# A change to a kernel

A Trainium2 kernel in Tile. Each change is traced through the code before it is run; then its result is given, and at the end why.

## The inputs

From the reference program:

~~~python
D_MODEL = 1024
BATCH = 1
SEQ = 512
DEPTH = 1
CTX_LEN = 256
GRID_W = 64
N_MOD = 6
EPS = 1e-6
MASK_VALUE = -1e30
CONV_W = 512
CONV_K = 3
HG_HEADS = 4
HG_DK = 128
HG_DV = 128
HG_WK = HG_HEADS * HG_DK
HG_WV = HG_HEADS * HG_DV
HG_CHUNK = 64
NA_HEADS = 8
NA_HD = 64
NA_W = NA_HEADS * NA_HD
WIN_R = 8
WIN_C = 16
QB_C = 16
KB_C = WIN_C + QB_C
N_EXPERTS = 16
CAP_FACTOR = 2
F_EXPERT = 2048
IN_WIDTHS = (CONV_W, CONV_W, CONV_W, HG_WK, HG_WV, HG_WK, HG_WK, HG_WV, NA_W, NA_W, NA_W, D_MODEL, D_MODEL, D_MODEL)
N_IN = sum(IN_WIDTHS)
IN_SPLITS = tuple(sum(IN_WIDTHS[:i + 1]) for i in range(len(IN_WIDTHS) - 1))
kernel_name = 'hybrid_conv_hgrn2_natten_ecmoe_dit'
_drawn_inputs = setup_inputs
def setup_inputs(seed: int = 0) -> dict:
    key = jax.random.key(seed)
    ks = jax.random.split(key, 24)
    D = D_MODEL
    def nrm(k, shape, s):
        return jax.random.normal(k, shape, jnp.float32) * s
    return {
        'x': nrm(ks[0], (BATCH, SEQ, D), 1.0),
        'c': nrm(ks[1], (BATCH, D), 1.0),
        'ctx': nrm(ks[2], (BATCH, CTX_LEN, D), 1.0),
        'c_ctx': nrm(ks[3], (D,), 1.0),
        'w_mod': nrm(ks[4], (DEPTH, D, N_MOD * D), 0.5 * D ** -0.5),
        'b_mod': nrm(ks[5], (DEPTH, N_MOD * D), 0.02),
        'norm1': 1.0 + nrm(ks[6], (DEPTH, D), 0.02),
        'w_in': nrm(ks[7], (DEPTH, D, N_IN), D ** -0.5),
        'conv_w': nrm(ks[8], (DEPTH, CONV_K, CONV_W), CONV_K ** -0.5),
        'hg_lb_logits': nrm(ks[9], (DEPTH, 2, HG_WK), 1.0),
        'hg_norm': 1.0 + nrm(ks[10], (DEPTH, HG_DV), 0.02),
        'na_q_norm': 1.0 + nrm(ks[11], (DEPTH, NA_HD), 0.02),
        'na_k_norm': 1.0 + nrm(ks[12], (DEPTH, NA_HD), 0.02),
        'na_rpb': nrm(ks[13], (DEPTH, NA_HEADS, 2 * WIN_R - 1, 2 * WIN_C - 1), 0.02),
        'w_br_a': nrm(ks[14], (DEPTH, CONV_W, D), CONV_W ** -0.5),
        'w_br_b': nrm(ks[15], (DEPTH, HG_WV, D), HG_WV ** -0.5),
        'w_br_c': nrm(ks[16], (DEPTH, NA_W, D), NA_W ** -0.5),
        'w_out': nrm(ks[17], (DEPTH, D, D), D ** -0.5),
        'norm2': 1.0 + nrm(ks[18], (DEPTH, D), 0.02),
        'w_router': nrm(ks[19], (DEPTH, D, N_EXPERTS), D ** -0.5),
        'w_e_gate': nrm(ks[20], (DEPTH, N_EXPERTS, D, F_EXPERT), D ** -0.5),
        'w_e_up': nrm(ks[21], (DEPTH, N_EXPERTS, D, F_EXPERT), D ** -0.5),
        'w_e_down': nrm(ks[22], (DEPTH, N_EXPERTS, F_EXPERT, D), F_EXPERT ** -0.5),
    }
def setup_inputs(seed=0):
    import zlib
    import numpy as np
    out = dict(_drawn_inputs(seed))
    spreads = {}
    factors = {'ctx': 13.239,
     'b_mod': 2.716,
     'norm1': 6.904,
     'hg_norm': 64.0,
     'na_q_norm': 64.0,
     'na_k_norm': 64.0,
     'na_rpb': 64.0,
     'norm2': 50.122,
     'c_ctx': 4.175}
    for name, (base, spread) in spreads.items():
        noise = np.random.default_rng([zlib.crc32(name.encode()), seed]).standard_normal(out[name].shape)
        drawn = base * np.exp(spread * noise) if base else spread * noise
        out[name] = jnp.asarray(drawn.astype(out[name].dtype))
    for name, factor in factors.items():
        out[name] = (out[name] * factor).astype(out[name].dtype)
    return out
~~~

## The kernel

This version passes the check below. Parts that the changes do not touch are left out, as marked.

~~~python
from contextlib import ExitStack
import numpy as np
import concourse.bass as bass
import concourse.tile as tile
from concourse import mybir
from concourse.masks import make_identity
from concourse._compat import with_exitstack
F32 = mybir.dt.float32
F32R = mybir.dt.float32r
U8 = mybir.dt.uint8
U32 = mybir.dt.uint32
AF = mybir.ActivationFunctionType
# ... lines 13 to 15 left out
D = 1024
T = 512
TC = 256
KT = D // 128
HEADS = 4
NAH = 8
NE = 16
# ... lines 23 to 31 left out
NRUN = NE
def chunk_columns():
    off = {}
    o = 0
    for name, w in (("ab", 512), ("ac", 512), ("au", 512), ("hq", 512), ("hi", 512), ("ff", 512), ("fb", 512),
                    ("hg", 512), ("nq", 512), ("nk", 512), ("nv", 512), ("ga", 1024), ("gb", 1024), ("gc", 1024)):
        off[name] = o
        o += w
    blk = lambda n, i: np.arange(off[n] + 128 * i, off[n] + 128 * i + 128)
    seq = []
    seq += [("hi", 0), ("hi", 1), ("hi", 2), ("hi", 3)]
    for h in range(HEADS):
        seq += [("ff", h), ("fb", h), ("hq", h), ("hg", h)]
# ... lines 45 to 52 left out
    return np.concatenate([blk(n, i) for n, i in seq])
def hgrn_masks():
    s, t = np.arange(128)[:, None], np.arange(128)[None]
    out = [((s // (2 * m) == t // (2 * m)) & (s // m != t // m)).astype(np.float32) for m in LEVELS]
    return np.concatenate(out, axis=1)
def bias_index():
    qr, qc = np.divmod(np.arange(128), 16)
    blk, rest = np.divmod(np.arange(256), 64)
    kr, kc = np.divmod(rest, 8)
    idx = np.zeros((128, 3, 256), np.int64)
    for t, cb in ((0, 0), (1, 1), (2, 3)):
        qcol = (cb * 16 + qc)[:, None]
        kcol = (KB0[cb] * 8 + blk * 8 + kc)[None]
        ws = np.clip(qcol - 8, 0, 48)
        ok = (kcol >= ws) & (kcol < ws + 16)
        dr = kr[None] - qr[:, None] + 7
        dc = np.clip(kcol - qcol + 15, 0, 30)
# ... lines 70 to 84 stand in the diff
    f = np.float32
    kt = lambda v: v.reshape(KT, 128).T
    out = {}
    out["x"] = a["x"][0]
    out["ctx"] = a["ctx"][0]
    out["cc"] = np.stack([kt(a["c"][0]), kt(a["c_ctx"])], axis=2)
    out["w_mod"] = a["w_mod"][0]
    out["b_mod"] = a["b_mod"][0]
    lb = a["hg_lb_logits"][0].reshape(2, HEADS, 128).transpose(2, 0, 1).reshape(128, 8)
    cw = a["conv_w"][0].reshape(3, 4, 128).transpose(2, 1, 0).reshape(128, 12)
    out["vecs"] = np.concatenate([kt(a["norm1"][0]), kt(a["norm2"][0]), lb, a["hg_norm"][0][:, None],
                                  np.tile(a["na_q_norm"][0], 2)[:, None], np.tile(a["na_k_norm"][0], 2)[:, None],
                                  cw], axis=1)
    w = a["w_in"][0][:, chunk_columns()]
    out["w_in"] = w.reshape(KT, 128, 34, 256).transpose(2, 1, 0, 3).reshape(34, 128, KT * 256)
    wb = np.stack([a["w_br_a"][0], a["w_br_b"][0], a["w_br_c"][0]])
    out["w_br"] = wb.reshape(3, 4, 128, 8, 128).transpose(3, 2, 0, 1, 4).reshape(8, 128, 12 * 128)
    out["w_out"] = a["w_out"][0].reshape(KT, 128, 4, 256).transpose(2, 1, 0, 3).reshape(4, 128, KT * 256)
    out["w_router"] = a["w_router"][0].reshape(KT, 128, NE).transpose(1, 0, 2).reshape(128, KT * NE)
    rp = np.concatenate([a["na_rpb"][0].reshape(NAH, 15 * 31), np.full((NAH, 1), NEG, f)], axis=1)
    out["bias"] = rp[:, bias_index().reshape(-1)].reshape(NAH, 128, 768)
    out["masks"] = hgrn_masks()
    out["consts"] = constants().reshape(128, -1)
    out["w_gate"] = a["w_e_gate"][0]
    out["w_up"] = a["w_e_up"][0]
    out["w_down"] = a["w_e_down"][0]
    return {k: np.ascontiguousarray(v) for k, v in out.items()}
@with_exitstack
def mixer_moe(ctx: ExitStack, tc: tile.TileContext, a, out, dbg=None):
    nc = tc.nc
    V, S, G, PE, SP = nc.vector, nc.scalar, nc.gpsimd, nc.tensor, nc.sync
    def pool(name, bufs=1, side="left", **k):
        p = tc.tile_pool(name=name, bufs=bufs, side=side, **k)
        return p, p.__enter__()
    psum = ctx.enter_context(tc.tile_pool(name="psum", bufs=1, space=PSUM))
    pbufs = {"pj": 3, "hg": 2, "tp": 1, "acc": 2}
    def bank(tag):
        return psum.tile([128, 512], F32, tag=tag, name=tag, bufs=pbufs[tag])
    per = ctx.enter_context(tc.tile_pool(name="per", bufs=1, side="left"))
    str_ = ctx.enter_context(tc.tile_pool(name="stream", bufs=1, side="left", reuse_waits="tile"))
# ... lines 125 to 128 left out
    def g512(dt=F32):
        return gen.tile([128, 512], dt, tag="g", name="g", bufs=NA_)
    def y512(dt=F32):
        return genb.tile([128, 512], dt, tag="y", name="y", bufs=NY)
    def t16(tag, dt=F32):
        return str_.tile([128, 4096], dt, tag=tag, name=tag, bufs={"A": 2, "W": 3, "C": 1}[tag])
    def small(shape, name, dt=F32):
        return per.tile(shape, dt, name=name)
# ... lines 137 to 142 left out
            while n < len(bg) and (n + 1) * total <= done * len(bg) + 1e-6:
                if bg[n] is not None:
                    bg[n]()
                n += 1
        for f in bg[n:]:
            if f is not None:
                f()
    xt = [[y512() for _ in range(2)] for _ in range(6)]
    def load_x(i):
        src = a["x"][i * 128:(i + 1) * 128] if i < 4 else a["ctx"][(i - 4) * 128:(i - 3) * 128]
        for hf in range(2):
            SP.dma_start(out=xt[i][hf], in_=src[:, hf * 512:(hf + 1) * 512])
    cc = small([128, KT, 2], "cc")
    SP.dma_start(out=cc, in_=a["cc"])
    for i in range(6):
# ... lines 158 to 167 stand in the diff
                                        ap=[[512, 4], [0, 32], [1, 512]]))
        return t
    brow0 = bias_row(0)
    wm0 = []
    def load_mod0(k):
        if k % 2 == 0:
            wmt.append(t16(("A", "A", "C", "W")[k // 2]).rearrange("p (u c) -> p u c", u=2))
        wm = wmt[-1][:, k % 2]
        SP.dma_start(out=wm, in_=a["w_mod"][k * 128:(k + 1) * 128, 0:2048])
        wm0.append(wm)
    wmt = []
    for k in range(8):
        load_mod0(k)
    ident = small([128, 128], "ident")
    make_identity(nc, ident)
    cs = small([128, KT, 32], "cs")
    V.memset(cs, 0.0)
    csg = small([128, KT, 2], "csg")
    S.activation(csg, cc, AF.Sigmoid)
    V.tensor_tensor(cs[:, :, 0:2], cc, csg, op=ALU.mult)
    def rsqrt_newton(v, sd, r, b):
        S.activation(sd, v, AF.Sqrt)
        V.reciprocal(r, sd)
        V.tensor_tensor(b, v, r, op=ALU.mult)
        V.scalar_tensor_tensor(b, b, -0.5, r, op0=ALU.mult, op1=ALU.mult)
        V.scalar_tensor_tensor(r, b, 1.5, r, op0=ALU.add, op1=ALU.mult)
    ssq = small([128, 6, 2], "ssq")
    v1 = small([128, 6], "v1")
    sd1, r1, b1 = small([128, 6], "sd1"), small([128, 6], "r1"), small([128, 6], "b1")
    xT, xcT = [None] * 8, [None] * 4
    def stats(i):
        for hf in range(2):
            dump = g512()
            S.activation(dump, xt[i][hf], AF.Square, accum_out=ssq[:, i, hf:hf + 1])
    def scales(lo, hi):
        sl = slice(lo, hi)
        V.tensor_tensor(v1[:, sl], ssq[:, sl, 0], ssq[:, sl, 1], op=ALU.add)
        V.tensor_scalar(v1[:, sl], v1[:, sl], 1.0 / D, EPS, op0=ALU.mult, op1=ALU.add)
# ... lines 206 to 212 left out
    for hf in range(2):
        for kk in range(4):
            pt = bank("pj")
            for i in range(4):
                PE.transpose(pt[:, 128 * i:128 * i + 128], xt[i][hf][:, 128 * kk:128 * kk + 128], ident)
            t = g512()
            (S.copy if kk % 2 else V.tensor_copy)(t, pt)
            xT[4 * hf + kk] = t
# ... lines 221 to 224 left out
    for hf in range(2):
        for k2 in range(2):
            pt = bank("pj")
# ... lines 228 to 231 left out
            t = g512()
            (S.copy if k2 % 2 else V.tensor_copy)(t, pt)
            xcT[2 * hf + k2] = t
    norm1, norm2 = vecs[:, 0:8], vecs[:, 8:16]
    lbl, hgn, qnw, knw, cw = vecs[:, 16:24], vecs[:, 24:25], vecs[:, 25:26], vecs[:, 26:27], vecs[:, 27:39]
    lbe = small([128, 8], "lbe")
    V.tensor_tensor(lbe, lbl, lbl, op=ALU.subtract)
    S.activation(lbe, lbe, AF.Exp)
    lbr = small([128, 8], "lbr")
    V.reciprocal(lbr, lbe)
    V.tensor_tensor(lbe, lbe, lbr, op=ALU.mult)
    lb = small([128, 8], "lb")
    V.tensor_tensor(lb, lbe, lbe, op=ALU.subtract)
    olb = small([128, 8], "olb")
    V.tensor_scalar(olb, lb, -1.0, 1.0, op0=ALU.mult, op1=ALU.add)
    nolb = small([128, 8], "nolb")
    V.tensor_scalar(nolb, lb, 1.0, None, op0=ALU.subtract)
    qn8 = small([128, 1], "qn8")
    V.tensor_scalar(qn8, qnw, 0.125, None, op0=ALU.mult)
# ... lines 251 to 258 stand in the diff
        pt = bank("tp")
        for i in range(4):
            PE.transpose(pt[:, 128 * i:128 * i + 128], mr[:, 128 * i:128 * i + 128], ident)
        mt = small([128, 4, 4, 2], f"modT{g}")
        V.tensor_copy(mt, pt.rearrange("p (i j x) -> p j i x", i=4, j=4)[:, :, :, 0:2])
        return mt.rearrange("p j i r -> p (j i) r")
    stream = []
    for c in range(22):
        stream.append((a["w_in"][c], 2048))
    c = 22
    for dt in range(KT):
        while 2 * (c - 22) < 3 * dt + 3:
            stream.append((a["w_in"][c], 2048))
            c += 1
        stream.append((a["w_br"][dt], 1536))
    for q in range(4):
        stream.append((a["w_out"][q], 2048))
    raws, parts = {}, {}
    wtiles = []
    def load_item(n):
        if n < len(stream) and n not in raws:
            src, w = stream[n]
            if not wtiles:
                wtiles.append(t16("W").rearrange("p (u c) -> p u c", u=2))
            raws[n] = wtiles[0][:, n % 2]
            SP.dma_start(out=raws[n][:, :w], in_=src)
    def split_item(n):
# ... lines 286 to 288 left out
        def piece(p):
            def f():
                if p == 0:
                    while len(wtiles) < 3:
                        wtiles.append(t16("W", F32R).rearrange("p (u c) -> p u c", u=2))
                    parts[n] = [t[:, n % 2] for t in wtiles[1:]]
                hi, lo = parts[n]
                sl = slice(w * p, w * p + w)
                S.copy(hi[:, sl], raws[n][:, sl])
# ... lines 298 to 300 left out
    pm = bank("acc")
    load_item(0)
    load_item(1)
    for k in range(KT):
        mod_mm(pm, k, [wm0[k][:, 512 * j:512 * j + 512] for j in range(4)])
    mod0 = mod_cols(0, mod_rows(pm, brow0))
    ga1 = small([128, KT, 2], "ga1")
    V.scalar_tensor_tensor(ga1, mod0[:, 8:16], 1.0, norm1.unsqueeze(2).broadcast_to([128, KT, 2]),
                           op0=ALU.add, op1=ALU.mult)
# ... lines 310 to 313 left out
    for k in range(KT):
        V.tensor_scalar(xT[k], xT[k], ga1[:, k, 0:1], mod0[:, k, 0:1], op0=ALU.mult, op1=ALU.add)
        S.copy(hT[0][:, k], xT[k])
# ... lines 317 to 319 left out
    for k in range(KT):
        src = xcT[k // 2][:, 256 * (k % 2):256 * (k % 2) + 256]
        V.tensor_scalar(src, src, ga1[:, k, 1:2], mod0[:, k, 1:2], op0=ALU.mult, op1=ALU.add)
        S.copy(hC[0][:, k], src)
        G.tensor_tensor(hC[1][:, k], src, hC[0][:, k].bitcast(F32), op=ALU.subtract)
    PASSES = ((0, 0), (0, 1), (1, 0))
    def use_item(n, blocks):
# ... lines 327 to 330 left out
        for i, (c, f) in enumerate(flat):
# ... lines 332 to 338 left out
            steps.append((c, g))
# ... lines 340 to 342 left out
    def proj(n, b, evac, with_ctx=False):
        st = {}
        def step(k):
            def f():
                if k == 0:
                    st["l"] = bank("pj")
                    st["c"] = bank("pj") if with_ctx else None
                w = w3(n)
                for p, (wi, xi) in enumerate(PASSES):
                    s0, s1 = (k == 0 and p == 0), (k == KT - 1 and p == 2)
                    wt = w[wi][:, k, 128 * b:128 * b + 128]
                    PE.matmul(st["l"], wt, hT[xi][:, k], start=s0, stop=s1)
                    if with_ctx:
                        PE.matmul(st["c"][:, :256], wt, hC[xi][:, k], start=s0, stop=s1)
# ... lines 357 to 359 left out
        return [(0.97 if with_ctx else 0.65, step(k)) for k in range(KT)]
    slabs, mods = {}, {}
    def load_slab(s):
        if s < 16 and s not in slabs:
            g, k = 1 + s // KT, s % KT
            slabs[s] = [g512() for _ in range(4)]
            for j in range(4):
                SP.dma_start(out=slabs[s][j], in_=a["w_mod"][k * 128:(k + 1) * 128,
                                                            g * 2048 + 512 * j:g * 2048 + 512 * j + 512])
    def mod_step(s):
        def f():
            g, k = 1 + s // KT, s % KT
            if k == 0:
                mods["b"] = bias_row(g)
                mods["p"] = bank("acc")
            for n in range(4):
# ... lines 376 to 393 stand in the diff
        mods["gb2"] = mods["c", 1][:, 8:16, 0]
    masks = small([128, 7, 128], "masks", U8)
    def load_masks():
        mflat = masks.rearrange("p l c -> p (l c)")
        for n in range(2):
            mt_ = g512()
            SP.dma_start(out=mt_[:, :448], in_=a["masks"][:, 448 * n:448 * n + 448])
            G.tensor_copy(mflat[:, 448 * n:448 * n + 448], mt_[:, :448])
        SP.dma_start(out=wr_sb, in_=a["w_router"].rearrange("p (k e) -> p k e", e=NE))
    mod_bg = [mod_step(s) for s in range(8)] + [mod_end(1)] + [mod_step(s) for s in range(8, 16)] + [mod_end(2), mod_5]
    hv_t = per.tile([128, 8, 512], F32, tag="acc", name="hv", bufs=1)
    hv = [hv_t[:, i] for i in range(6)]
    def value_steps(n):
        steps = []
        for i2 in range(3):
            st = {}
            for u in range(2):
                for kh in range(4):
                    def f(i2=i2, u=u, kh=kh, st=st):
                        if u == 0 and kh == 0:
                            st["p"] = bank("pj")
                        w = w3(n)
                        i = 2 * i2 + u
                        src = hT if i < 4 else hC
                        ts = slice(128 * (i % 4), 128 * (i % 4) + 128)
                        for k in (2 * kh, 2 * kh + 1):
                            for p, (wi, xi) in enumerate(PASSES):
                                PE.matmul(st["p"][:, 256 * u:256 * u + 256], src[xi][:, k, ts], w[wi][:, k],
                                          start=(k == 0 and p == 0), stop=(k == KT - 1 and p == 2))
                        if u == 1 and kh == 3:
                            S.copy(hv_t[:, 2 * i2:2 * i2 + 2, 256 * n:256 * n + 256],
                                   st["p"].rearrange("p (u c) -> p u c", u=2))
                    steps.append((0.65, f))
        return steps
    yv = [[None] * 4 for _ in range(3)]
    def split_y(br, i, full):
        hi, lo = y512(F32R), y512(F32R)
        S.copy(hi, full)
        V.tensor_tensor(lo, full, hi.bitcast(F32), op=ALU.subtract)
        yv[br][i] = (hi, lo)
    def rsqrt_steps(st, ss_fn, n, scale):
        def a0():
            pn = ss_fn()
            st["v"], st["r"], st["t"] = g512(), g512(), g512()
            V.tensor_scalar(st["v"][:, :n], pn[:, :n], scale, EPS, op0=ALU.mult, op1=ALU.add)
        def a1():
            r = st["r"][:, :n]
            S.activation(r, st["v"][:, :n], AF.Ln)
            S.activation(r, r, AF.Exp, scale=-0.5)
        def a2():
# ... lines 444 to 446 left out
            V.scalar_tensor_tensor(r, t, 1.5, r, op0=ALU.add, op1=ALU.mult)
# ... lines 448 to 450 left out
    def head_proj(h):
        x = {"K": [], "T0": [], "Q": [], "st": []}
        n0 = 2 + 2 * h
        def ev_f(d):
            def f(pl, pc):
                if d == 0:
                    x["kc"], x["tc"], x["tw"] = g512(), g512(), g512()
                    x["TW"] = [g512(), g512()]
                kc, tcx, tcw = x["kc"], x["tc"], x["tw"]
                li = slice(4 * d + h, 4 * d + h + 1)
                k0, t0 = y512(), y512()
                cs_ = slice(256 * d, 256 * d + 256)
                S.activation(t0, pl, AF.Sigmoid)
                S.activation(tcx[:, cs_], pc[:, :256], AF.Sigmoid)
                V.tensor_scalar(k0, t0, 1.0, nolb[:, li], op0=ALU.subtract, op1=ALU.mult)
                V.tensor_scalar(t0, t0, olb[:, li], lb[:, li], op0=ALU.mult, op1=ALU.add)
                V.tensor_scalar(kc[:, cs_], tcx[:, cs_], 1.0, nolb[:, li], op0=ALU.subtract, op1=ALU.mult)
                V.tensor_scalar(tcx[:, cs_], tcx[:, cs_], olb[:, li], lb[:, li], op0=ALU.mult, op1=ALU.add)
                x["K"].append(k0)
                x["T0"].append(t0)
                src, off, n = tcx, 256 * d, 256
                woff = 256 * d
                for m in LEVELS + (128,):
                    tv = src[:, off:off + n].rearrange("p (b h) -> p b h", h=2)
                    kv = halves(kc, m, 256 * d, 256)[:, :, d, :]
                    G.tensor_tensor(kv, kv, tv[:, :, 1 - d:2 - d].broadcast_to([128, 128 // m, m]), op=ALU.mult)
                    if m < 128:
                        G.tensor_tensor(tcw[:, woff:woff + n // 2], tv[:, :, 0], tv[:, :, 1], op=ALU.mult)
                        src, off, n = tcw, woff, n // 2
                        woff += n
            return f
        def ev_q(pq):
            q = x["q"] = g512()
            S.activation(q, pq, AF.Sigmoid)
            V.tensor_tensor(q, q, pq, op=ALU.mult)
            ks = x["ks"] = g512()
            V.tensor_tensor(ks, x["K"][0], x["K"][1], op=ALU.add)
            for d in range(2):
                qd = g512()
                V.tensor_tensor(qd, q, x["T0"][d], op=ALU.mult)
                x["Q"].append(qd)
        def ev_g(pg):
            gs = x["gs"] = g512()
# ... lines 494 to 498 left out
    def head_steps(h, x):
        hs = slice(128 * h, 128 * h + 128)
        ops = []
        def diag():
            pd = bank("hg")
            for i in range(4):
                sl = slice(128 * i, 128 * i + 128)
                PE.matmul(pd[:, sl], x["ks"][:, sl], x["q"][:, sl], start=True, stop=True)
            x["A"] = g512()
            S.copy(x["A"], pd)
# ... lines 509 to 511 left out
        ops.append(diag)
        def copies(l):
            m = LEVELS[l]
            kk, qq = g512(), g512()
            for d in range(2):
                S.copy(halves(kk, m)[:, :, d], halves(x["K"][d], m)[:, :, d])
                S.copy(halves(qq, m)[:, :, 1 - d], halves(x["Q"][d], m)[:, :, 1 - d])
            x["c", l] = (kk, qq)
        def update(l):
            def f():
                m = LEVELS[l]
                sh = [128, 256 // m, m]
                for d in range(2):
                    src, off, n = x["tl"][d]
                    tv = src[:, off:off + n].rearrange("p (b h) -> p b h", h=2)
# ... lines 527 to 537 left out
        def level(l):
            def f():
                kk, qq = x.pop(("c", l))
                pl = bank("hg")
                for i in range(4):
                    sl = slice(128 * i, 128 * i + 128)
                    PE.matmul(pl[:, sl], kk[:, sl], qq[:, sl], start=True, stop=True)
# ... lines 545 to 548 left out
        def ctx_keys():
            pkc = bank("tp")
            for i in range(4):
                PE.transpose(pkc[:, 128 * i:128 * i + 128], x["kc"][:, 128 * i:128 * i + 128], ident)
            x["kcT"] = g512()
            S.copy(x["kcT"], pkc)
        for l in range(len(LEVELS)):
            ops += [update(l), level(l)]
            if l == 4:
                ops.append(ctx_keys)
        ORD = ((0, 1, 2, 3), (3, 2, 1, 0))
        def key_rows(d):
            def f():
                od = ORD[d]
                pk = bank("tp")
                for i in od[:3]:
                    PE.transpose(pk[:, 128 * i:128 * i + 128], x["K"][d][:, 128 * i:128 * i + 128], ident)
                kT = x["kT", d] = g512()
                lo3 = 128 * min(od[:3])
                S.copy(kT[:, lo3:lo3 + 384], pk[:, lo3:lo3 + 384])
            return f
        def states(d):
            def f():
                od = ORD[d]
                kT = x["kT", d]
                pS = bank("hg")
# ... lines 575 to 577 left out
                for n, i in enumerate(od[:3]):
                    PE.matmul(pS[:, 128 * (n + 1):128 * (n + 2)], kT[:, 128 * i:128 * i + 128], hv[i][:, hs],
                              start=True, stop=True)
                sd = g512()
                V.tensor_copy(sd[:, 128 * od[0]:128 * od[0] + 128], pS[:, 0:128])
                wo = x["wo"][d] - 4
                for n in range(3):
                    i, j = od[n], od[n + 1]
                    V.scalar_tensor_tensor(sd[:, 128 * j:128 * j + 128], sd[:, 128 * i:128 * i + 128],
                                           x["TW"][d][:, wo + i:wo + i + 1], pS[:, 128 * (n + 1):128 * (n + 2)],
                                           op0=ALU.mult, op1=ALU.add)
                x["st"].append(sd)
            return f
        ops += [key_rows(0), key_rows(1), states(0), states(1), None, None]
        def outp(i):
            def f():
                if i == 0:
                    x["po"] = bank("acc")
                po = x["po"]
                sl = slice(128 * i, 128 * i + 128)
# ... lines 598 to 600 left out
                if i == 3:
                    x["o"], x["sq"] = g512(), g512()
# ... lines 603 to 608 left out
        def ssum():
            pn = bank("tp")
            PE.matmul(pn, ones, x["sq"], start=True, stop=True)
# ... lines 612 to 620 left out
        ops.append(fin)
# ... lines 622 to 626 left out
    def norm_steps(raw, wcol):
        st = {}
        def ss():
            pn = bank("tp")
            PE.matmul(pn, bo64, st["sq"], start=True, stop=True)
            return pn
        def pre():
            st["sq"] = g512()
# ... lines 635 to 639 left out
    nk, nkc, nq = [g512() for _ in range(4)], [g512() for _ in range(2)], []
    later = []
    def ev_k(i):
        def f(pl, pc):
            S.copy(perm_k(nk[i]), nat_k(pl))
            S.copy(nkc[i // 2][:, 256 * (i % 2):256 * (i % 2) + 256], pc[:, :256])
        return f
    nv = {}
    def ev_v(i):
        def f(pl, pc):
            t, t2 = g512(), g512()
            S.copy(perm_k(t), nat_k(pl))
            S.copy(t2[:, :256], pc[:, :256])
            nv["t", i] = (t, t2)
        return f
    def v_rows(i):
        def f(part):
            def g():
                t, t2 = nv["t", i]
                chs = slice(128 * i, 128 * i + 128)
                pt = bank("tp")
                if part < 2:
                    us = range(4) if part == 0 else range(4, 7)
                    for n, u in enumerate(us):
                        PE.transpose(pt[:, 128 * n:128 * n + 128], t[:, 64 * u:64 * u + 128], ident)
                    n = len(us)
                    (V.tensor_copy if part else S.copy)(nv["lat"][:, us[0]:us[0] + n, chs],
                                                        pt[:, :128 * n].rearrange("p (n c) -> p n c", n=n))
                else:
                    for u in range(2):
                        PE.transpose(pt[:, 128 * u:128 * u + 128], t2[:, 128 * u:128 * u + 128], ident)
                    S.copy(nv["ctx"][:, :, chs], pt[:, :256].rearrange("p (n c) -> p n c", n=2))
# ... lines 672 to 675 left out
    def att_load(hp):
        for t in range(3):
            b_ = gen.tile([128, 2, 256], F32, tag="bias", name="bias", bufs=4)
            SP.dma_start(out=b_, in_=a["bias"][2 * hp:2 * hp + 2, :, 256 * t:256 * t + 256].rearrange("u p k -> p u k"))
            ast["b", hp, t] = b_
    def att_slot(n):
        def f():
            if n < 32:
# ... lines 684 to 686 left out
                r = slice(64 * u, 64 * u + 64)
                qs = nq[hp][r, 128 * cb:128 * cb + 128]
                ps = bank("hg")
# ... lines 690 to 692 left out
                st_ = gen.tile([128, 4], F32, tag="st", name="st", bufs=4)
                V.tensor_tensor(ps[:, 0:256], ps[:, 0:256], ast["b", hp, BTYPE[cb]][:, u], op=ALU.add)
                V.tensor_reduce(st_[:, 0:1], ps, axis=AX.X, op=ALU.max, negate=True)
                p = g512()
                S.activation(p, ps, AF.Exp, bias=st_[:, 0:1], accum_out=st_[:, 1:2])
# ... lines 698 to 702 left out
            if 0 <= n - 2 < 32:
                p, _ = ast.pop(("p", n - 2))
                pt = bank("tp")
                for c in range(4):
                    PE.transpose(pt[:, 128 * c:128 * c + 128], p[:, 128 * c:128 * c + 128], ident)
                pT = g512()
                S.copy(pT, pt)
                ast["t", n - 2] = pT
            if 0 <= n - 3 < 32:
                hp, cb, u = au[n - 3]
                pT = ast.pop(("t", n - 3))
                if (n - 3) % 8 == 0:
                    ast["o"] = bank("acc")
                po = ast["o"]
                vs = (nv["lat"][:, KB0[cb]], nv["lat"][:, KB0[cb] + 2], nv["ctx"][:, 0], nv["ctx"][:, 1])
                r = slice(64 * u, 64 * u + 64)
                hc = slice(128 * hp + 64 * u, 128 * hp + 64 * u + 64)
# ... lines 720 to 722 left out
                if (n - 3) % 8 == 7:
                    hi, lo = g512(F32R), g512(F32R)
                    S.copy(nat_q(hi), perm_q(po))
# ... lines 726 to 729 left out
    def ev_c(i):
        def f(p):
            cst["c", i] = g512()
            S.copy(cst["c", i], p)
        return f
    def ev_u(i):
        def f(pu):
            v = cst.pop(("c", i))
            V.tensor_tensor(v, v, pu, op=ALU.mult)
            y = cst["y", i] = g512()
            t3 = [cw[:, 3 * i + n:3 * i + n + 1] for n in range(3)]
            V.tensor_scalar(y, v, t3[1], None, op0=ALU.mult)
            V.scalar_tensor_tensor(y[:, 1:512], v[:, 0:511], t3[0], y[:, 1:512], op0=ALU.mult, op1=ALU.add)
            V.scalar_tensor_tensor(y[:, 0:511], v[:, 1:512], t3[2], y[:, 0:511], op0=ALU.mult, op1=ALU.add)
        return f
    def ev_b(i):
        def f(pb):
            y = cst.pop(("y", i))
# ... lines 748 to 762 left out
    def ev_gate(n):
        def f(pg):
            s_ = g512()
# ... lines 766 to 772 left out
    def merge_item(dt):
        n = item_of["b", dt]
        blocks = []
        for br in range(3):
            st = {}
            def step(k, br=br, st=st):
                def f():
                    wb = [t[:, :1536].rearrange("p (k c) -> p k c", k=12) for t in parts[n]]
                    if k == 0:
                        st["p"] = bank("pj")
                    for p, (wi, xi) in enumerate(PASSES):
                        PE.matmul(st["p"], wb[wi][:, 4 * br + k], yv[br][k][xi], start=(k == 0 and p == 0),
                                  stop=(k == 3 and p == 2))
                    if k == 3:
                        sg = sgs[3 * dt + br]
                        V.tensor_tensor(sg, sg, st["p"], op=ALU.mult)
                        if br == 2:
                            s0, s1, s2 = [sgs.pop(3 * dt + i) for i in range(3)]
                            G.tensor_tensor(s0, s0, s1, op=ALU.add)
                            V.tensor_tensor(s0, s0, s2, op=ALU.add)
                            hi, lo = (hm[0][:, dt], hm[1][:, dt]) if dt < 4 else (g512(F32R), g512(F32R))
                            S.copy(hi, s0)
                            V.tensor_tensor(lo, s0, hi.bitcast(F32), op=ALU.subtract)
                            mm[dt] = (hi, lo)
                return f
            blocks.append([(0.65, step(k)) for k in range(4)])
        return use_item(n, blocks)
    chunks = []
    for e in range(NRUN):
        for j in range(2):
            for src in (a["w_gate"], a["w_up"]):
# ... lines 804 to 810 stand in the diff
    def ring_load():
        n = ring["n"]
        if n >= len(chunks):
            return
        ring["n"] += 1
# ... lines 816 to 826 stand in the diff
    load_masks()
    x0, f0 = head_proj(0)
    fg = use_item(0, [value_steps(0)]) + use_item(1, [value_steps(1)]) + f0
    weave(fg, mod_bg)
    xs = [x0]
    rest = []
    def mix(core, ops, every=3):
        res, ops = [], list(ops)
        for i, f in enumerate(core):
            res.append(f)
            if i % every == every - 1 and ops:
                res.append(ops.pop(0))
        return res + ops
    for h in range(1, HEADS):
        xh, fh = head_proj(h)
        xs.append(xh)
# ... lines 843 to 851 left out
    nv["lat"] = per.tile([128, 8, 512], F32, tag="acc", name="nvl", bufs=1)
    nvc = gen.tile([128, 2, 512], F32, tag="nvc", name="nvc", bufs=1)
# ... lines 854 to 863 left out
    for c in range(2):
        n = 14 + c
        fg += use_item(n, [proj(n, b, (lambda i: lambda p: S.copy(perm_q(nq[i]), nat_q(p)))(2 * c + b))
                           for b in range(2)])
    nq += [g512() for _ in range(4)]
# ... lines 869 to 887 left out
    weave(fg[:cut], nrm)
    weave(fg[cut:], [att_slot(n) for n in range(35)])
    hm_ = t16("C", F32R).rearrange("p (v k t) -> p v k t", v=2, k=4)
    hm += [hm_[:, 0], hm_[:, 1]]
    if dbg:
        for n, br in enumerate("abc"):
            for i in range(4):
                dbg(f"y{br}{i}", yv[n][i])
    c = 2
    acc = per.tile([128, 4, 1024], F32, tag="acc", name="acc", bufs=1)
    for dt in range(KT):
        while 2 * c < 3 * dt + 3:
            weave(gate_item(c), [])
            c += 1
        if dt == 4:
            SP.dma_start(out=acc, in_=a["x"].rearrange("(t p) d -> p t d", p=128))
# ... lines 904 to 910 stand in the diff
        PE.matmul(pm, sel, mods["r", 1], start=True, stop=True)
        S.copy(m2b[u], pm)
    wrg = small([128, KT, NE], "wrg")
    V.tensor_tensor(wrg, wr_sb, ga2.unsqueeze(2).broadcast_to([128, KT, NE]), op=ALU.mult)
    gbb = g512()
    lg_bias = small([128, NE], "lg_bias")
    plg = bank("acc")
    for k in range(KT):
        sl = slice(128 * (k % 4), 128 * (k % 4) + 128)
        V.tensor_copy(gbb[:, sl], gb2[:, k:k + 1].broadcast_to([128, 128]))
        PE.matmul(plg[:, 64:80], gbb[:, sl], wr_sb[:, k], start=(k == 0), stop=(k == KT - 1))
    V.tensor_copy(lg_bias, plg[:, 64:80])
    ssq2 = small([128, 4, 4], "ssq2")
    def out_steps(q):
        n = n_out + q
        steps = []
        for i2 in range(2):
            st = {}
            for u in range(2):
                for kh in range(4):
                    def f(i2=i2, u=u, kh=kh, st=st):
                        if u == 0 and kh == 0:
                            st["p"] = bank("pj")
                        w = w3(n)
                        ts = slice(128 * (2 * i2 + u), 128 * (2 * i2 + u) + 128)
                        for k in (2 * kh, 2 * kh + 1):
                            for p, (mi, wi) in enumerate(PASSES):
                                PE.matmul(st["p"][:, 256 * u:256 * u + 256], mm[k][mi][:, ts], w[wi][:, k],
                                          start=(k == 0 and p == 0), stop=(k == KT - 1 and p == 2))
                        if u == 1 and kh == 3:
                            t = g512()
# ... lines 942 to 945 left out
                            av = acc[:, 2 * i2:2 * i2 + 2, 256 * q:256 * q + 256]
                            V.tensor_tensor(av, av, t3, op=ALU.add)
                            for v in range(2):
                                dump = g512()
                                S.activation(dump[:, :256], acc[:, 2 * i2 + v, 256 * q:256 * q + 256], AF.Square,
                                             accum_out=ssq2[:, 2 * i2 + v, q:q + 1])
                    steps.append((0.65, f))
        return use_item(n, [steps])
    def router_steps(q):
        st = {}
        def tr(k):
            def f():
                pt = bank("hg")
                for i in range(4):
                    PE.transpose(pt[:, 128 * i:128 * i + 128], acc[:, i, 128 * k:128 * k + 128], ident)
                st[k] = g512()
                (S.copy if k % 2 else V.tensor_copy)(st[k], pt)
            return f
        def lgt(k):
            def f():
                for i in range(4):
                    PE.matmul(plg[:, 16 * i:16 * i + 16], st[k][:, 128 * i:128 * i + 128], wrg[:, k],
                              start=(k == 0 and i == 0), stop=(k == KT - 1), skip_group_check=True)
            return f
        return [tr(2 * q), tr(2 * q + 1), lgt(2 * q), lgt(2 * q + 1)]
    for q in range(4):
# ... lines 972 to 977 stand in the diff
    wk = ctx.enter_context(tc.tile_pool(name="wk", bufs=2, side="right", reuse_waits="tile"))
    xn = wk.tile([128, 4, D], F32, name="xn", bufs=1)
    ringD.append(ctx.enter_context(tc.tile_pool(name="ringD", bufs=1, side="right", reuse_waits="tile")))
    for _ in range(5):
        ring_load()
    v2 = small([128, 4], "v2")
    V.tensor_reduce(v2, ssq2, axis=AX.X, op=ALU.add)
# ... lines 985 to 990 stand in the diff
    V.tensor_tensor(lg, pl3, r2.unsqueeze(2).broadcast_to([128, 4, NE]), op=ALU.mult)
    V.tensor_tensor(lg, lg, lg_bias.unsqueeze(1).broadcast_to([128, 4, NE]), op=ALU.add)
    V.tensor_reduce(mx, lg, axis=AX.X, op=ALU.max)
    V.tensor_tensor(lg, lg, mx.unsqueeze(2).broadcast_to([128, 4, NE]), op=ALU.subtract)
    S.activation(lg, lg, AF.Exp)
    zs = small([128, 4], "zs")
    V.tensor_reduce(zs, lg, axis=AX.X, op=ALU.add)
    V.reciprocal(zs, zs)
    V.tensor_tensor(lg, lg, zs.unsqueeze(2).broadcast_to([128, 4, NE]), op=ALU.mult)
    paf = bank("tp")
    for i in range(4):
        PE.transpose(paf[:NE, 128 * i:128 * i + 128], lg[:, i], ident)
    aff = wk.tile([NE, 512], F32, tag="s", name="aff")
    slot = wk.tile([128, CAP], F32, name="slot", bufs=1)
    G.iota(slot, pattern=[[1, CAP]], base=1, channel_multiplier=0, allow_small_or_imprecise_dtypes=True)
    for i in range(4):
        S.activation(xn[:, i], acc[:, i], AF.Copy, scale=r2[:, i:i + 1])
    if dbg:
        dbg("aff", aff)
    m8 = small([NE, 8], "m8")
# ... lines 1011 to 1016 stand in the diff
    sel = wk.tile([128, 4 * NE], F32, name="sel", bufs=1)
    V.tensor_scalar(sel, pt[:, :4 * NE], -1.0, None, op0=ALU.is_equal)
    pc = bank("acc")
    PE.matmul(pc[:, :4 * NE], tri, sel, start=True, stop=False, skip_group_check=True)
    for i in range(1, 4):
        PE.matmul(pc[:, NE * i:4 * NE], ones, sel[:, :4 * NE - NE * i], start=False, stop=(i == 3),
                  skip_group_check=True)
    pos = wk.tile([128, 4, NE], F32, name="pos", bufs=1)
    V.tensor_tensor(pos.rearrange("p i e -> p (i e)"), sel, pc[:, :4 * NE], op=ALU.mult)
    xps = {}
    def chosen(pr):
        ot = wk.tile([128, 512], F32, tag="s", name="ot")
        sh = [128, 4, 2, CAP]
        V.tensor_tensor(ot.rearrange("p (i v c) -> p i v c", i=4, v=2),
                        slot.unsqueeze(1).unsqueeze(1).broadcast_to(sh),
                        pos[:, :, 2 * pr:2 * pr + 2].unsqueeze(3).broadcast_to(sh), op=ALU.is_equal)
        t = wk.tile([128, KT, 128], F32, tag="xe", name="xe", bufs=1)
        for h4 in range(2):
            px = bank("hg")
            for k in range(4):
                kk = 4 * h4 + k
                sl = slice(128 * k, 128 * k + 128)
                for i in range(4):
                    PE.matmul(px[:, sl], xn[:, i, 128 * kk:128 * kk + 128], ot[:, 128 * i:128 * i + 128],
                              start=(i == 0), stop=(i == 3))
            for k in range(4):
                kk = 4 * h4 + k
                sl = slice(128 * k, 128 * k + 128)
                if k % 2:
                    S.activation(t[:, kk], px[:, sl], AF.Identity, scale=ga2[:, kk:kk + 1], bias=gb2[:, kk:kk + 1])
                else:
                    V.tensor_scalar(t[:, kk], px[:, sl], ga2[:, kk:kk + 1], gb2[:, kk:kk + 1],
                                    op0=ALU.mult, op1=ALU.add)
# ... lines 1050 to 1052 left out
    def next_weights():
        n = used[0]
        used[0] += 1
        return ring.pop(n)
    est = {}
    def hidden(e, j, which):
        xp = xps[e // 2]
        pg = bank("pj")
        for kh in range(2):
            wt = next_weights()
            for k in range(4):
                kk = 4 * kh + k
                for u in range(2):
                    PE.matmul(pg[64 * u:64 * u + 64], xp[:, kk, 64 * (e % 2):64 * (e % 2) + 64],
                              wt[:, k, 512 * u:512 * u + 512], start=(kk == 0), stop=(kk == KT - 1))
            del wt
            ring_load()
        if which == 0:
            s_ = est["s", j] = wk.tile([128, 512], F32, tag="s", name="s")
            S.activation(s_, pg, AF.Silu)
        else:
            V.tensor_tensor(est["s", j], est["s", j], pg, op=ALU.mult)
    def turn(j):
        s_ = est.pop(("s", j))
        pt = bank("tp")
        for c in range(4):
            PE.transpose(pt[:, 128 * c:128 * c + 128], s_[:, 128 * c:128 * c + 128], ident)
        at = est["a", j] = wk.tile([128, 4, 2, 64], F32, tag="at", name="at")
        S.copy(at.rearrange("p c u t -> p (c u t)"), pt)
    def down(e, c):
        if c == 0:
            est["y"] = bank("acc")
        wt = next_weights()
        for k in range(4):
            lhs = est["a", c // 2][:, k, c % 2]
            for u in range(2):
                PE.matmul(est["y"][64 * u:64 * u + 64], lhs, wt[:, k, 512 * u:512 * u + 512],
                          start=(c == 0 and k == 0), stop=(c == 3 and k == 3))
        del wt
        ring_load()
    def spread(e):
        ow = wk.tile([128, 4, 2, CAP], F32, tag="s", name="ow")
        for i in range(4):
            V.tensor_scalar(ow[:, i], slot.unsqueeze(1).broadcast_to([128, 2, CAP]), pos[:, i, e:e + 1],
                            lg[:, i, e:e + 1], op0=ALU.is_equal, op1=ALU.mult)
        pt = bank("tp")
        for i in range(4):
            PE.transpose(pt[:, 128 * i:128 * i + 128], ow[:, i].rearrange("p u c -> p (u c)"), ident)
        est["w"] = wk.tile([128, 512], F32, tag="oht", name="oht", bufs=1)
# ... lines 1102 to 1110 stand in the diff
                pc = bank("hg")
                PE.matmul(pc, oht[64 * u:64 * u + 64, 128 * i:128 * i + 128], ye[64 * u:64 * u + 64],
# ... lines 1113 to 1120 stand in the diff
        if e:
            combine()
# ... lines 1123 to 1140 stand in the diff
    import concourse.bacc as _bacc
    import concourse.tile as _tile
    from concourse import mybir as _mybir
    from concourse.bass_utils import run_bass_kernel_spmd as _run
    nc = _bacc.Bacc("TRN2", target_bir_lowering=False, num_devices=1)
    arrays, args = {}, {}
    for name, v in layout(inputs).items():
        arrays[f"in_{name}_dram"] = v
        args[name] = nc.dram_tensor(f"in_{name}_dram", v.shape, _mybir.dt.from_np(v.dtype), kind="ExternalInput").ap()
    out = nc.dram_tensor("out_0_dram", (T, D), _mybir.dt.from_np(np.dtype("float32")), kind="ExternalOutput").ap()
    with _tile.TileContext(nc) as tc:
        mixer_moe(tc, args, out)
    r = _run(nc, [arrays], core_ids=[0])
    return r.results[0]["out_0_dram"].reshape(1, T, D)
~~~

## The check

Each version is built for the chip and then run in the instruction-level simulator with its race detector on. The run must end, and the outputs must be finite and agree with the reference within bounds. A version can fail by a data race, a semaphore race, a deadlock, NaN or inf, wrong values, a read of memory that it has not written, or a refusal by the build. The simulator fills memory that was never written with NaN and refuses most reads of bytes that still belong to an earlier tile. Tile gives a tile its slot at its first write; tiles of one tag take their slots in the order in which the code first writes them, while other ready work may be reordered; a deadlock over slots is found when the kernel is built.

## Change 1, to the kernel above

~~~diff
--- before.py
+++ after.py
@@ -70,15 +70,15 @@
         idx[:, t] = np.where(ok, dr * 31 + dc, 15 * 31)
     return idx
 def constants():
-    c = np.zeros((128, 6, 128), np.float32)
+    c = np.zeros((128, 7, 128), np.float32)
     p = np.arange(128)
     c[:, 0] = p[:, None] // 64 == p[None] // 64
     c[:, 1] = 1.0
     c[0, 2] = 1.0
     c[32, 3] = 1.0
-    c[64, 4, 0:64] = 1.0
-    c[96, 4, 64:128] = 1.0
-    c[:, 5] = p[:, None] <= p[None]
+    c[64, 4] = 1.0
+    c[96, 5] = 1.0
+    c[:, 6] = p[:, None] <= p[None]
     return c
 def layout(inp):
     a = {k: np.asarray(v) for k, v in inp.items()}
@@ -158,10 +158,10 @@
         load_x(i)
     vecs = small([128, 39], "vecs")
     SP.dma_start(out=vecs, in_=a["vecs"])
-    consts = small([128, 6, 128], "consts")
+    consts = small([128, 7, 128], "consts")
     SP.dma_start(out=consts, in_=a["consts"].rearrange("p (a b) -> p a b", b=128))
     wr_sb = small([128, KT, NE], "wr_sb")
-    bo64, ones, sel0, sel32, sel5, tri = [consts[:, i] for i in range(6)]
+    bo64, ones, sel0, sel32, sel64, sel96, tri = [consts[:, i] for i in range(7)]
     def bias_row(g):
         t = g512()
         SP.dma_start(out=t, in_=bass.AP(tensor=a["b_mod"].tensor, offset=a["b_mod"].offset + g * 2048,
@@ -251,8 +251,8 @@
     def mod_mm(pm, k, wm):
         for j in range(4):
             PE.matmul(pm[32 * j:32 * j + 32], cs[:, k], wm[j], start=(k == 0), stop=(k == KT - 1))
-    def mod_rows(pm, brow):
-        mr = g512()
+    def mod_rows(pm, brow, keep=False):
+        mr = small([128, 512], "mod_r") if keep else g512()
         V.tensor_tensor(mr, pm, brow, op=ALU.add)
         return mr
     def mod_cols(g, mr):
@@ -376,18 +376,13 @@
                 load_slab(s + n)
             mod_mm(mods["p"], k, slabs.pop(s) if k < KT else None)
             if k == KT - 1:
-                mods["r", g] = mod_rows(mods["p"], mods["b"])
+                mods["r", g] = mod_rows(mods["p"], mods["b"], g == 2)
         return f
     def mod_end(g):
         def f():
             mods["c", g] = mod_cols(g, mods["r", g])
         return f
     def mod_5():
-        pm5 = bank("tp")
-        PE.matmul(pm5, sel5, mods["r", 2], start=True, stop=True)
-        m5 = small([128, 512], "mod5")
-        V.tensor_copy(m5, pm5)
-        mods["m5"] = m5
         ga2 = small([128, KT], "ga2")
         V.scalar_tensor_tensor(ga2, mods["c", 2][:, 0:8, 0], 1.0, norm2, op0=ALU.add, op1=ALU.mult)
         mods["ga2"] = ga2
@@ -804,7 +799,9 @@
                 for kh in range(2):
                     chunks.append(src[e, 512 * kh:512 * kh + 512, 1024 * j:1024 * j + 1024])
         for c in range(4):
-            chunks.append(a["w_down"][e, 512 * c:512 * c + 512])
+            h, r = c // 2, c % 2
+            chunks.append(a["w_down"][e, 1024 * r:1024 * r + 1024, 512 * h:512 * h + 512] if e == NE - 1 else
+                          a["w_down"][e, 512 * c:512 * c + 512])
     ring = {"n": 0}
     RING = ["A"] * 2 + ["B"] * 2 + ["W"] * 3 + ["C", "D"]
     ringB, ringD = [], []
@@ -816,11 +813,11 @@
         tag = RING[n % len(RING)]
         pl = {"B": ringB, "D": ringD}.get(tag)
         t = pl[0].tile([128, 4096], F32, tag=tag, name=tag, bufs={"B": 2, "D": 1}[tag]) if pl else t16(tag)
-        t = t.rearrange("p (k f) -> p k f", k=4)
         src = chunks[n].rearrange("(k p) f -> p k f", p=128)
+        t = t.rearrange("p (k f) -> p k f", f=src.shape[2])
         if n == len(chunks) - 1:
-            for k in range(4):
-                SP.dma_start(out=t[:, k], in_=src[:, k])
+            for k0, k1 in ((0, 2), (2, 4), (4, 6), (6, 7), (7, 8)):
+                SP.dma_start(out=t[:, k0:k1], in_=src[:, k0:k1])
         else:
             SP.dma_start(out=t, in_=src)
         ring[n] = t
@@ -904,7 +901,7 @@
         weave(merge_item(dt), [])
     p3.__exit__(None, None, None)
     ringB.append(ctx.enter_context(tc.tile_pool(name="ringB", bufs=1, side="left", reuse_waits="tile")))
-    ga2, gb2, mod5 = mods["ga2"], mods["gb2"], mods["m5"]
+    ga2, gb2 = mods["ga2"], mods["gb2"]
     m2b = [g512(), g512()]
     for u, sel in enumerate((sel0, sel32)):
         pm = bank("tp")
@@ -972,6 +969,7 @@
         weave(out_steps(q), [ring_load] + (router_steps(q - 1) if q else []))
     for f in router_steps(3):
         f()
+    S.activation(ga1[:, 0, 0:1], ga1[:, 0, 0:1], AF.Sqrt)
     if dbg:
         dbg("x1", acc)
     p2.__exit__(None, None, None)
@@ -985,6 +983,7 @@
     V.tensor_scalar(v2, v2, 1.0 / D, EPS, op0=ALU.mult, op1=ALU.add)
     sd2, r2, b2 = small([128, 4], "sd2"), small([128, 4], "r2"), small([128, 4], "b2")
     rsqrt_newton(v2, sd2, r2, b2)
+    S.activation(sd2, sd2, AF.Exp)
     lg = wk.tile([128, 4, NE], F32, name="lg", bufs=1)
     mx = small([128, 4], "mx")
     pl3 = plg[:, 0:64].rearrange("p (i e) -> p i e", i=4)
@@ -1011,6 +1010,11 @@
     for n in range(CAP // 8):
         V.max(m8, paf[:NE] if n == 0 else aff)
         V.match_replace(aff, m8, paf[:NE] if n == 0 else aff, -1.0)
+    mod5 = wk.tile([128, D], F32, name="mod5", bufs=1)
+    for u, sl_ in enumerate((sel64, sel96)):
+        pm = bank("hg")
+        PE.matmul(pm, sl_, mods["r", 2], start=True, stop=True)
+        S.copy(mod5[:, 512 * u:512 * u + 512], pm)
     pt = bank("tp")
     for i in range(4):
         PE.transpose(pt[:, NE * i:NE * i + NE], aff[:, 128 * i:128 * i + 128], ident[:NE, :NE])
@@ -1102,9 +1106,12 @@
         S.copy(est["w"], pt)
     def weigh(e):
         ye = wk.tile([128, 512], F32, tag="ye", name="ye", bufs=1)
-        V.tensor_tensor(ye, mod5, est.pop("y"), op=ALU.mult)
+        y = est.pop("y")
+        for u in range(2):
+            us = slice(64 * u, 64 * u + 64)
+            V.tensor_tensor(ye[us], mod5[us, 512 * u:512 * u + 512], y[us], op=ALU.mult)
         est["c"] = (est.pop("w"), ye)
-    def combine(last=False):
+    def combine():
         oht, ye = est.pop("c")
         for i in range(4):
             for u in range(2):
@@ -1113,8 +1120,25 @@
                           start=True, stop=True)
                 av = acc[:, i, 512 * u:512 * u + 512]
                 V.tensor_tensor(av, av, pc, op=ALU.add)
-                if last:
-                    SP.dma_start(out=out[128 * i:128 * i + 128, 512 * u:512 * u + 512], in_=av)
+    def down_half(e, h, r):
+        if r == 0:
+            est["y"] = bank("acc")
+        wt = next_weights()
+        for k in range(8):
+            kk, u = 8 * r + k, k % 2
+            PE.matmul(est["y"][64 * u:64 * u + 64], est["a", kk // 8][:, kk % 4, kk // 4 % 2], wt[:, k],
+                      start=(kk < 2), stop=(kk >= 14))
+        if r == 1:
+            ye = est["ye"] = wk.tile([128, 512], F32, tag="ye", name="ye", bufs=1)
+            V.tensor_tensor(ye, mod5[:, 512 * h:512 * h + 512], est.pop("y"), op=ALU.mult)
+    def combine_half(h):
+        ye = est.pop("ye")
+        for i in range(4):
+            pc = bank("hg")
+            PE.matmul(pc, est["w"][:, 128 * i:128 * i + 128], ye, start=True, stop=True)
+            av = acc[:, i, 512 * h:512 * h + 512]
+            V.tensor_tensor(av, av, pc, op=ALU.add)
+            SP.dma_start(out=out[128 * i:128 * i + 128, 512 * h:512 * h + 512], in_=av)
     for e in range(NRUN):
         hidden(e, 0, 0)
         hidden(e, 0, 1)
@@ -1123,18 +1147,26 @@
         hidden(e, 1, 0)
         turn(0)
         hidden(e, 1, 1)
+        if e == NE - 1:
+            spread(e)
+            down_half(e, 0, 0)
+            turn(1)
+            down_half(e, 0, 1)
+            down_half(e, 1, 0)
+            combine_half(0)
+            down_half(e, 1, 1)
+            combine_half(1)
+            break
         down(e, 0)
         down(e, 1)
         turn(1)
-        if e % 2 and e + 1 < NE:
+        if e % 2:
             chosen((e + 1) // 2)
         spread(e)
         down(e, 2)
         down(e, 3)
         weigh(e)
-    if NRUN:
-        combine(True)
-    else:
+    if NRUN < NE:
         SP.dma_start(out=out.rearrange("(t p) d -> p t d", p=128), in_=acc)
     order.__exit__(None, None, None)
 def kernel(**inputs):
~~~

### Trace

1. Hunks in order.
- `constants`, `consts`: 6 blocks become 7; `sel5` becomes `sel64`, `sel96`; `tri` moves to index 6.
- `mod_rows`: `keep` puts the g=2 rows in a `per` tile, `mod_r`.
- `mod_5`: the `sel5` matmul, its "tp" bank and the `mod5` small tile go.
- `chunks`: the last expert's four down chunks become [1024, 512].
- `ring_load`: the view follows `f=src.shape[2]`; the last chunk arrives in five pieces.
- Two in-place ScalarE activations: Sqrt on `ga1[:, 0, 0:1]`, Exp on `sd2`.
- `mod5` becomes a `wk` tile [128, 1024], filled through two "hg" banks.
- `weigh` works per half; `down_half`, `combine_half` and a `break` at expert 15 are added.

2. Constants. `c[64, 4] = 1.0` fills row 64 of block 4, so lhsT `sel64` copies row 64 of the rhs to all 128 output partitions. Row 96 goes the same way through `sel96`. The unpack has seven names for seven blocks, and `tri` matches `c[:, 6]`. The host array is 896 wide, which is 7 x 128. This agrees.

3. Is row 64 of `mods["r", 2]` the right row? `mod_mm` puts slab j at partitions 32j. Group 2 covers columns 4096 to 6143, so j=2 is 5120:5632 and j=3 is 5632:6144, the sixth modulation vector. Row 64 is `cs` column 0, made from `c`. All 32 columns of `cs` are set by `V.memset(cs, 0.0)`, so every row of `pm` is written. The late read happens after `p2.__exit__`; `small([128, 512], "mod_r")` lies in `per`, which stays open. That closes the lifetime.

4. Is `mod5` written before use? Both halves are copied by `S.copy(mod5[:, 512 * u:...], pm)` before `weigh` is called. "hg" has two slots and its earlier users, the router transposes, have been copied out. The fp32 matmul fills 512 columns, one bank.

5. Space in the tail, in bytes per partition. `wk`: xn 16384, lg 256, s 4096, slot, sel and pos 768, xe 4096, at 4096, oht 2048, ye 2048, mod5 4096, together 37888 with CAP=64. ringD 16384, stream 98304, ringB 32768 and the `acc` tag 16384 bring it to 201728. The printed small tiles of `per`, padded to 32, come to about 10.6 KB (consts 3584, mod_r 2048, cs 1024, masks 896 and the rest). The sum is near 212350 against about 212,800. It fits narrowly on printed tiles; tiles in left-out lines cannot be counted, and the same holds for the earlier phase, where `per` grew by 512 and NA_, NY are not shown.

6. Chunks and ring. A normal chunk is [512, 1024]: k=4, f=1024. For e=15, c=0..3 give (h,r) = (0,0), (0,1), (1,0), (1,1), each k=8, f=512, 4096 elements. The calls `down_half` run in exactly that order. The five pieces 0:2, 2:4, 4:6, 6:7, 7:8 cover k=0..7.

7. `down_half` indices. `turn(j)` lays out `at[p, c, u, t]` for f = 1024j + 512u + 128c + p. For r=1, k=5: kk=13, row block 1024 + 640; the lhs is `est["a", 1][:, 1, 1]`, f = 1024 + 512 + 128 = 1664. These match. Even k goes to partitions 0:64, odd k to 64:128. `start` is true for kk=0 and 1, one for each partition half, so each clears its own quadrants only. `stop` is true at kk=14 and 15.

8. Does the combine add the two partial sums? `ow` repeats the slots over its u dimension, so `est["w"]` has the same 64 rows twice; contracting 128 rows with `ye` adds the even and odd sums. `ye` is scaled by `mod5[:, 512 * h:...]`, equal on all partitions. This is correct.

9. Slots at expert 15. Expert 14's `oht` and `ye` are consumed by `if e: combine()` before `spread(15)`. Tag s holds `s` of j=1 and `ow`; `s` of j=0 was transposed by `turn(0)`. `ye` of h=0 is read by `combine_half(0)` before `down_half(1, 1)` writes the next. "acc" has two banks for two `y`. No cycle appears. `chosen` is not called for pair 8, because e=15 leaves by `break`. The output DMAs cover 4 x 2 blocks after the final add.

10. `weigh`: `mod5[us, ...]` is in SBUF, `y[us]` in PSUM, both starting at partition 0 or 64. One PSUM input, which the Trainium skill's PSUM page permits.

11. Sqrt on `ga1`: can it be negative? `ga1 = (1 + scale) * norm1`, `norm1` about 6.9. The scale has standard deviation near 0.5 x 0.6 = 0.3, so 128 channels give a negative one with perhaps 6 percent chance, and then NaN. `ga1` is not read later in printed code.

12. Exp on `sd2`: how large is `sd2`? It is `sqrt(v2)`, the row rms of x1. `norm1` of 6.9 makes h, and so each projection, about 7. The conv branch multiplies c by u (`V.tensor_tensor(v, v, pu, ...)`), convolves, and in the part left out evidently combines with the b projection: 7 cubed, about 350. The HGRN branch carries `hg_norm` of 64 and a gate of the projection, up to about 300. With gates that behave as sigmoids the merge is about 300, `w_out` keeps that scale, and the first gate of rms 0.3 leaves about 70 to 100 per token. The gate code is left out, so this is an estimate.

13. fp32 `exp` overflows above 88.7. With 512 tokens around 70 to 100, `S.activation(sd2, sd2, AF.Exp)` very likely writes inf in some entries. Who reads it? `r2` was finished by `rsqrt_newton` before, and no later printed line reads `sd2`. The inf therefore stays out of `out`; it matters if non-finite values on the way are caught.

14. Weighing. The data path of the new tail closes: indices, accumulation, slots and order all agree, and the output values should be right. Space is narrow but fits on printed tiles. The remaining fault is the warm-up Exp, fed with an rms that these scaled inputs push past the fp32 range; the warm-up Sqrt is a smaller risk of the same kind. The forecast is inf on the way at `sd2`, held with moderate confidence because the value is never consumed.

Verdict before the run: it produces NaN or inf (chance of passing: 42 in 100).

### Result

The version produced NaN or inf.

~~~text
NonfiniteError: dt.float32@sd2_6435_set:[[4, 128], [1, 4]]_acted has 466 nonfinite elements, 91.015625%
~~~

## Trying a fix

Steps 12 and 13 found this fault: the message's `sd2` is the [128, 4] tile that `AF.Exp` overwrites, and 466 of its 512 entries overflowed. The repair must bound that argument; step 11's `AF.Sqrt` on `ga1` needs an input that cannot be negative.

~~~diff
--- before.py
+++ after.py
@@ -970,5 +970,5 @@
     for f in router_steps(3):
         f()
-    S.activation(ga1[:, 0, 0:1], ga1[:, 0, 0:1], AF.Sqrt)
+    S.activation(csg[:, 0, 0:1], csg[:, 0, 0:1], AF.Sqrt)
     if dbg:
         dbg("x1", acc)
@@ -984,5 +984,5 @@
     sd2, r2, b2 = small([128, 4], "sd2"), small([128, 4], "r2"), small([128, 4], "b2")
     rsqrt_newton(v2, sd2, r2, b2)
-    S.activation(sd2, sd2, AF.Exp)
+    S.activation(sd2, sd2, AF.Exp, scale=-1.0)
     lg = wk.tile([128, 4, NE], F32, name="lg", bufs=1)
     mx = small([128, 4], "mx")
~~~

`sd2` is a square root, so `exp(-sd2)` lies between 0 and 1. `csg` holds sigmoids, is written whole, lies in `per` and has its printed reader long before. Both warm-ups keep their function and place, and no tile or byte is added. The remaining risks are a left-out reader of `csg` and a fault in the new expert tail, which the message may have hidden; its indices and slots agree, so a pass is likely. Chance of passing: 89 in 100.

The patched version passed the check.

The run confirms that both warm-ups together pass; the patched version was not run on a chip. The negated scale cures the overflow: `sd2` stays a live operand, but its Exp now cannot exceed 1. The `csg` hunk was not tested alone, so its need is not proven, and that no left-out line reads `csg` later is likely rather than shown. No part of the change is given up.

## Why change 1 failed

The deciding rule comes from the message: the checker rejects non-finite elements in an activation's result, even when no printed line reads it. Before the change no such Exp ran on `sd2`; the next printed Exp, on `lg`, follows the subtraction of the row maximum, which holds its argument at or below 0.

On a chip (not run) the output would not suffer. Tile orders the overwrite after the reciprocal's read of `sd2`, and no later printed line reads `sd2`. Only the checker objects.

The trace in hindsight. The forecast was right. Steps 12 and 13 decided it: the rms was set against 88.7, and `sd2` was found to have no later printed reader.

Step 12 rested on left-out gate and branch lines, and its 70 to 100 was an estimate; the message puts about nine tokens in ten above the bound. Step 5's total also rested on unseen tiles; reaching simulation settles that the space fitted.

Step 11's Sqrt doubt was sound, about 6 percent over 128 channels, but no message showed it in this run. The patched version lacks that risk, since it takes the root of a sigmoid in `csg`. Its pass, with the same tail, also bears out steps 6 to 9.

To carry over. When a change adds an activation whose result nobody uses, work out the range of its input against the function's domain and fp32 limits. This check rejects an unread inf too, so a safe operand is one whose construction keeps it where the function is finite: a sigmoid serves for either warm-up here, and a negated root for Exp but not for Sqrt.
